# A change to a kernel

A Trainium2 kernel in raw Bass. Each change is traced through the code before it is run; then its result is given, and at the end why.

## The inputs

From the reference program:

~~~python
D_MODEL = 1024
BATCH = 1
SEQ = 512
DEPTH = 1
CHUNK = 64
Q_BLOCK = 128
HEAD_DIM = 64
N_DIFF_HEADS = 4
N_SB_HEADS = 8
DIFF_WIDTH = N_DIFF_HEADS * 2 * HEAD_DIM
SB_WIDTH = N_SB_HEADS * HEAD_DIM
MIX_WIDTH = DIFF_WIDTH + SB_WIDTH
IN_WIDTH = 3 * MIX_WIDTH
D_FF = 4 * D_MODEL
ROPE_THETA = 10000.0
NORM_EPS = 1e-6
N_MOD = 6
DEPTH_2 = 2
N_MIXERS = 2
EXPAND = 2
D_INNER = EXPAND * D_MODEL
CONV_WIDTH = 31
CONV_IN_PROJ = 3 * D_INNER
RET_HEADS = 4
RET_QK_DIM = D_MODEL // RET_HEADS
RET_V_DIM = D_INNER // RET_HEADS
RET_IN_PROJ = 2 * RET_HEADS * RET_QK_DIM + 2 * D_INNER
CHUNK_2 = 128
ROPE_BASE = 10000.0
EPS = 1e-6
N_CONV_LAYERS = (DEPTH_2 + 1) // 2
N_RET_LAYERS = DEPTH_2 // 2
_first_inputs = second_inputs
_narrow_inputs = second_inputs
M_HEADS = 8
M_DQK = 64
M_DV = 128
M_QK = M_HEADS * M_DQK
M_V = M_HEADS * M_DV
M_CONV = 4
S_HEADDIM = 64
S_INNER = D_MODEL
S_HEADS = S_INNER // S_HEADDIM
S_GROUPS = 4
S_STATE = 128
S_CONV = 4
D_FF_3 = 2752
FFN_CONV = 3
def setup_inputs(seed=0):
    out = dict(first_inputs(seed))
    for name, value in second_inputs(seed + 1).items():
        if name != "x":
            out[name + "_2"] = value
    for name, value in third_inputs(seed + 2).items():
        if name != "x":
            out[name + "_3"] = value
    return out
def setup_inputs(seed=0):
    import zlib
    import numpy as np
    out = dict(_drawn_inputs(seed))
    spreads = {}
    factors = {'mix_norm_g': 3.235, 'lambda_q1': 5.858, 'lambda_k2': 8.0, 'diff_subln_g': 4.43}
    for name, (base, spread) in spreads.items():
        noise = np.random.default_rng([zlib.crc32(name.encode()), seed]).standard_normal(out[name].shape)
        drawn = base * np.exp(spread * noise) if base else spread * noise
        out[name] = __import__('jax').numpy.asarray(drawn.astype(out[name].dtype))
    for name, factor in factors.items():
        out[name] = (out[name] * factor).astype(out[name].dtype)
    return out
~~~

## The kernel

This version passes the check below. Parts that the changes do not touch are left out, as marked.

~~~python
import math
from contextlib import ExitStack, contextmanager
import concourse.bass as bass
import numpy as np
from concourse import mybir
F32 = mybir.dt.float32
F32R = mybir.dt.float32r
I32 = mybir.dt.int32
ALU = mybir.AluOpType
ACT = mybir.ActivationFunctionType
AX_X = mybir.AxisListType.X
ds = bass.ds
P = 128
S = 512
NB = S // P
# ... lines 16 to 25 left out
M_HEADS, M_CONV = 8, 4
# ... lines 27 to 30 left out
CONST_SQ = ["ident", "ones", "rot", "diff_mask", "strict", "strict_neg", "neg_upper", "neg_ones", "causal_neg"]
def constants():
# ... lines 33 to 42 left out
    sq = {
        "ident": np.eye(P, dtype=f),
# ... lines 45 to 47 left out
        "strict": (row < col).astype(f),
# ... lines 49 to 53 left out
    squares = np.concatenate([sq[n] for n in CONST_SQ], 1)
# ... lines 55 to 80 left out
def col(st, name, c, rows=P):
# ... lines 82 to 135 left out
        before = meeting(nc, f"{name}{n}")
# ... lines 137 to 158 left out
def load_parts(nc, st, t):
# ... lines 160 to 167 left out
    moves, r, st.col0 = [], 0, {}
# ... lines 169 to 171 left out
        st.col0[name] = r
        full = n // P
        at = 0
# ... lines 175 to 220 left out
    def _(act):
# ... lines 222 to 227 left out
        for n, (name, h) in enumerate((("m_i_bias_3", M_HEADS), ("m_f_bias_3", M_HEADS),
# ... lines 229 to 235 left out
    def _(act):
        act.wait_ge(lam_done, 1)
        act.activation(st.small[:, 2:4], st.small[:, 0:2], ACT.Exp).then_inc(lam_done, 1)
# ... lines 239 to 242 left out
    def _(pe):
        pe.wait_ge(squares_in, 16)
        pe.wait_ge(x_in, 16)
        for c in range(KC):
            if c >= 4:
                pe.wait_ge(x_out, c - 3)
            for b in range(NB):
                mm = pe.transpose(st.PS[:, c % 4, b * P:(b + 1) * P], xt[:, b, c * P:(c + 1) * P], st.ident)
            mm.then_inc(xt_turned, 1)
    @columns.tensor
    def _(pe):
        pe.wait_ge(rows_in, 16 * len(moves))
        for s in range(8):
            mm = pe.transpose(st.PS[:, 4 + s // 4, (s % 4) * P:(s % 4) * P + used[s]],
                              rows[0:used[s], s, :], st.ident[0:used[s], 0:used[s]])
# ... lines 258 to 260 left out
    def _(dve):
# ... lines 262 to 264 left out
        for k, name in enumerate(("ident", "causal_neg", "strict_neg")):
            dve.tensor_copy(st.round_sq[:, k, :], st.sq[name])
# ... lines 267 to 271 left out
    def _(dve):
# ... lines 273 to 276 left out
        dve.tensor_reduce(st.small[:, 0:1], lam[:, 4, :], AX_X, ALU.add)
        dve.tensor_reduce(st.small[:, 1:2], lam[:, 5, :], AX_X, ALU.add).then_inc(lam_done, 1)
# ... lines 279 to 281 left out
        dve.tensor_scalar(st.neg_lam, st.small[:, 4:5], -LAMBDA_INIT, None, ALU.add)
        dve.tensor_scalar(st.subln, col(st, "diff_subln_g", 0), 1.0 - LAMBDA_INIT, None, ALU.mult)
    return part, columns, lam_part
def modulation_parts(nc, st, t, c_act):
# ... lines 286 to 342 left out
    def accumulate(dve, tile, even, odd):
        for k in range(KC):
# ... lines 345 to 347 left out
            else:
                dve.scalar_tensor_tensor(a, tile[:, k, :], silu_c[:, k:k + 1], a, ALU.mult, ALU.add)
# ... lines 350 to 361 left out
    def bias_and_gain(dve, a, b, norm, name):
        dve.tensor_tensor(st.mod[:, a:b], st.PS[:, 6, a:b],
                          st.params[:, st.col0["ada_b"] + a:st.col0["ada_b"] + b], ALU.add)
        dve.drain()
        g = st.params[:, st.col0[name]:st.col0[name] + KC]
        dve.scalar_tensor_tensor(st.gain[:, norm * KC:(norm + 1) * KC],
                                 st.mod[:, 24 * norm + 8:24 * norm + 16], 1.0, g, ALU.add, ALU.mult)
# ... lines 369 to 375 left out
    def _(dve):
        dve.drain()
        with dve.Fori(0, later // N) as i:
            for s in range(N):
# ... lines 380 to 383 left out
                dve.tensor_tensor(even.rearrange("p a n -> p (a n)"), even.rearrange("p a n -> p (a n)"), odd_sum, ALU.add)
# ... lines 385 to 398 left out
def norm_part(nc, st, name, src, width, eps, gain, shift=None, out=None, split=None, centre=False,
# ... lines 400 to 408 left out
    NSQ = 4
    TOTAL, SUMSQ = (st.PS[:, k, :] for k in banks)
    sq = scratch[:, 0:NSQ, :]
# ... lines 412 to 417 left out
    def _(pe):
# ... lines 419 to 425 left out
        for c in range(n):
            pe.wait_ge(squared, c + 1)
            pe.matmul(SUMSQ, st.ones, sq[:, c % NSQ, :], start=(c == 0), stop=(c == n - 1)).then_inc(added, 1)
    @part.scalar
    def _(act):
        act.drain()
        for c in range(n):
# ... lines 433 to 438 left out
            act.activation(sq[:, c % NSQ, :], src[c], ACT.Square).then_inc(squared, 1)
        act.wait_ge(added, n)
        act.activation(sq[:, 0, :], SUMSQ, ACT.Ln, bias=st.eps_col(eps), scale=1.0 / width)
        act.drain()
        act.activation(rstd, sq[:, 0, :], ACT.Exp, scale=-0.5).then_inc(rstd_in, 1)
# ... lines 444 to 462 left out
    def _(dve):
# ... lines 464 to 472 left out
        def lo(c):
            dve.wait_ge(hi_in, c + 1)
            dve.scalar_tensor_tensor(split[1][c], y[c], shift[c] if b_folded else 0.0,
                                     split[0][c].bitcast(F32), ALU.add, ALU.subtract).then_inc(lo_in, 1)
# ... lines 477 to 520 left out
        at = [q for q, ph in enumerate(self.phases) if ph.dve]
        return i * len(at) + (self.post0 + at.index(p) + 1)
    def staged_at(self, i, p):
        at = [q for q, ph in enumerate(self.phases) if ph.stages]
        return i * len(at) + (self.stage0 + at.index(p) + 1)
    def made_at(self, i, p):
        at = [q for q, ph in enumerate(self.phases) if ph.halves]
# ... lines 528 to 585 left out
        before = sum((g.base + q) % 2 == slot for q in range(p))
# ... lines 587 to 727 left out
def to_chunks(st, c0, func=ACT.Copy, scale=1.0, step=4):
# ... lines 729 to 744 left out
def add_to_x(st, gate=None, x_scale=1.0):
    def dve(e, acc, i, p):
        for b in range(2):
            x = st.X[:, ds(i * 4 + (2 * p + b), 1), :]
            a = acc[:, b:b + 1, :]
            if gate is not None:
                ins = e.scalar_tensor_tensor(x, a, gate[:, ds(i * 4 + (2 * p + b), 1)], x, ALU.mult, ALU.add)
            else:
                ins = e.scalar_tensor_tensor(x, x, x_scale, a, ALU.mult, ALU.add)
# ... lines 754 to 757 left out
def rope_part(nc, st, t):
# ... lines 759 to 766 left out
    def _(pe):
        for c in range(8):
            if c >= 4:
                pe.wait_ge(by_sin, c - 3)
            pe.matmul(st.PS[:, c % 4, :], st.sq["rot"], st.A[:, c, :], start=True, stop=True).then_inc(rotated, 1)
# ... lines 772 to 778 left out
    def _(dve):
        dve.wait_ge(tables_in, 16)
        for c in range(8):
# ... lines 782 to 785 left out
            dve.tensor_tensor(st.A[:, c, :], st.A[:, c, :], st.spare[:, 2 + c % 2, :], ALU.add).then_inc(done, 1)
            dve.drain()
    return part
def attention_part(nc, st):
    ctx = ExitStack()
    (scored, maxed, exped, weighted, turned, wt_copied, summed, squared, ss_in, rstd_in, head_out) = sems(
        nc, ctx, "diff", "scored maxed exped weighted turned wt_copied summed squared ss rstd head_out")
# ... lines 793 to 811 left out
    def _(pe):
        def scores(n):
            h, qb = divmod(n, NB)
            if n >= 1:
                pe.wait_ge(exped, n)
# ... lines 817 to 820 left out
        def turn(n):
# ... lines 822 to 827 left out
            for kb in range(qb + 1):
                mm = pe.transpose(TURNED[:, kb * P:(kb + 1) * P], E(n, 0)[:, kb * P:(kb + 1) * P], st.ident)
# ... lines 830 to 844 left out
        def logits(h):
# ... lines 846 to 848 left out
            for b in range(NB):
                mm = pe.matmul(area(Z, b), st.A[half, 16 + c, b * P:(b + 1) * P], st.A[half, 12 + c, b * P:S],
                               start=(b != 3), stop=True, skip_group_check=True)
            mm.then_inc(z_in, 1)
        def suffix_sums(h):
            pe.wait_ge(sp_in, h + 1)
            for b in range(NB):
                for i in range(b, NB):
                    pe.matmul(area(Z, b, i), st.sq["neg_upper"] if i == b else st.sq["neg_ones"],
                              area(SP, i), start=False, stop=False, skip_group_check=True)
                mm = pe.matmul(area(Z, b)[:, 0:P], st.ident_r, st.strict_neg_r,
                               start=False, stop=True, skip_group_check=True)
            mm.then_inc(suffixed, 1)
        def values(h):
# ... lines 863 to 866 left out
            for b in range(NB):
                mm = pe.matmul(S_OUT[half, b * P:S], st.A[:, 20 + b, h * 64:(h + 1) * 64], area(AW, b),
                               start=(b == 0), stop=(b == NB - 1), skip_group_check=True)
# ... lines 870 to 889 left out
    def _(act):
        def softplus(h):
# ... lines 892 to 896 left out
            act.activation(L, L, ACT.Exp, scale=-1.0)
            act.drain()
            act.activation(L, L, ACT.Ln, bias=1.0).then_inc(logged, 1)
        def attend(h):
# ... lines 901 to 903 left out
            act.activation(AW, Z, ACT.Exp).then_inc(a_in, 1)
# ... lines 905 to 907 left out
        def exps(n):
# ... lines 909 to 912 left out
            for m in range(2):
                act.activation(E(n, m)[:, 0:w], SCORES(m)[:, 0:w], ACT.Exp, bias=cols(n)[:, 2 + m:3 + m],
                               scale=scale, accum_out=cols(n)[:, 4 + m:5 + m])
            act.drain().then_inc(exped, 1)
# ... lines 917 to 925 left out
        def head_rstd(h):
# ... lines 927 to 931 left out
            act.activation(RSTD, LN, ACT.Exp, scale=-0.5).then_inc(rstd_in, 1)
# ... lines 933 to 951 left out
    def _(dve):
        def add_max(h):
# ... lines 954 to 956 left out
            dve.scalar_tensor_tensor(SP, Z, 0.0, L, ALU.max, ALU.add)
            dve.drain()
            for b in range(NB):
                ins = dve.tensor_tensor(area(SP, b)[:, 0:P], area(SP, b)[:, 0:P], st.sq["strict"], ALU.mult)
            dve.drain().then_inc(sp_in, 1)
        def maxima(n):
            dve.wait_ge(scored, n + 1)
            w = (n % NB + 1) * P
            for m in range(2):
                dve.tensor_tensor(SCORES(m)[:, w - P:w], SCORES(m)[:, w - P:w], st.sq["diff_mask"], ALU.add)
# ... lines 967 to 970 left out
        def weights(n):
            dve.wait_ge(exped, n + 1)
# ... lines 973 to 978 left out
            dve.scalar_tensor_tensor(E(n, 0)[:, 0:w], E(n, 1)[:, 0:w], cols(n)[:, 8:9], E(n, 0)[:, 0:w],
                                     ALU.mult, ALU.add).then_inc(weighted, 1)
# ... lines 981 to 994 left out
def rotary_parts(nc, st, t, memory_free, chunk_ready):
# ... lines 996 to 1011 left out
    def _(dve):
# ... lines 1013 to 1017 left out
        dve.tensor_scalar(turns, ang, 1.0 / (2.0 * math.pi), ROUND, ALU.mult, ALU.add)
        dve.drain()
        dve.tensor_scalar(turns, turns, -ROUND, None, ALU.add)
        for part in TWO_PI:
            dve.drain()
            dve.scalar_tensor_tensor(ang, turns, -part, ang, ALU.mult, ALU.add)
# ... lines 1024 to 1026 left out
    def _(dve):
# ... lines 1028 to 1030 left out
        dve.tensor_scalar(cos, cos, -2.0, 1.0, ALU.mult, ALU.add)
        dve.drain()
        for n in range(8):
# ... lines 1034 to 1041 left out
            dve.tensor_tensor(x2, R(2), R(3), ALU.add)
            dve.drain()
    return tables, sines, turn
def retention_part(nc, st, t):
# ... lines 1046 to 1049 left out
    W = lambda b: st.spare[:, 4 + b, :]
# ... lines 1051 to 1056 left out
    def _(pe):
        for h in range(RET_HEADS):
# ... lines 1059 to 1069 left out
            for e in range(4):
                for b in range(NB):
                    mm = pe.matmul(st.PS[:, 2 + e, b * P:S], st.A[:, 16 + 4 * b + h, e * P:(e + 1) * P],
                                   W(b)[:, 0:S - b * P], start=(b == 0), stop=(b == NB - 1), skip_group_check=True)
# ... lines 1074 to 1079 left out
    def _(act):
        for h in range(RET_HEADS):
# ... lines 1082 to 1089 left out
            act.activation(SQ(h)[1], SQ(h)[0], ACT.Exp, scale=-0.5).then_inc(rstd_in, 1)
    @part.vector
    def _(dve):
# ... lines 1093 to 1098 left out
        for h in range(RET_HEADS):
            for b in range(NB):
# ... lines 1101 to 1104 left out
                dve.tensor_tensor(W(b)[:, 0:S - b * P], st.PS[:, n % 2, 0:S - b * P],
# ... lines 1106 to 1110 left out
def heads_with_one(st):
    flat = st.A[:, 8:17, :].rearrange("p c n -> p (c n)")
    return flat[:, 0:NB * M_HEADS * (P + 1)].rearrange("p (b h n) -> p b h n", b=NB, h=M_HEADS)
# ... lines 1114 to 1117 left out
    return act
def gates_parts(nc, st, rows_ready):
    ctx = ExitStack()
    biased, logged, scanned, turned, m_ready, floor_in = sems(nc, ctx, "gates", "biased logged scanned turned m floor")
    hs = slice(0, M_HEADS)
    g_i, g_f, t1, t2, F, negM, floor, one = (st.A[hs, c, :] for c in range(24, 32))
    part, rest = Part(ctx), Part(ExitStack())
    @part.vector
    def _(dve):
        dve.memset(one, 1.0)
        dve.wait_ge(*rows_ready())
        dve.tensor_scalar(g_i, g_i, st.heads[hs, 0:1], None, ALU.add)
        dve.tensor_scalar(g_f, g_f, st.heads[hs, 1:2], None, ALU.add).then_inc(biased, 1)
        dve.wait_ge(logged, 1)
        dve.drain()
        dve.scalar_tensor_tensor(t2, g_f, 0.0, t1, ALU.min, ALU.subtract)
        dve.drain()
        dve.tensor_tensor_scan(F, one, t2, 0.0, ALU.mult, ALU.add)
        dve.drain()
        dve.tensor_tensor(g_i, g_i, F, ALU.subtract).then_inc(scanned, 1)
        dve.drain()
        dve.tensor_tensor_scan(t1, g_i, g_i, MASKED, ALU.max, ALU.max)
        dve.drain()
        dve.tensor_scalar(negM, t1, -1.0, None, ALU.mult)
        dve.tensor_tensor(t2, F, t1, ALU.add).then_inc(m_ready, 1)
    @rest.vector
    def _(dve):
        dve.drain()
        dve.memset(st.Bh[:, 0:2, :].bitcast(F32), 0.0)
        dve.memset(heads_with_one(st)[:, :, :, P], 1.0)
        dve.drain()
        dve.tensor_copy(st.Bh[hs, 0, :], negM)
        dve.drain()
        dve.tensor_tensor(st.Bh[hs, 1, :], negM, st.Bh[hs, 0, :].bitcast(F32), ALU.subtract)
        dve.wait_ge(turned, 1)
        dve.tensor_copy(st.cols[:, 0:16 * NB].rearrange("p (b n h) -> p n b h", b=NB, n=2),
                        st.PS[:, 6, 0:2 * NB * M_HEADS].rearrange("p (n b h) -> p n b h", n=2, b=NB))
    @part.scalar
    def _(act):
        act.wait_ge(biased, 1)
        act.activation(t1, g_f, ACT.Abs)
        act.drain()
        act.activation(t1, t1, ACT.Exp, scale=-1.0)
        act.drain()
        act.activation(t1, t1, ACT.Ln, bias=1.0).then_inc(logged, 1)
        act.wait_ge(m_ready, 1)
        act.activation(floor, t2, ACT.Exp, scale=-1.0).then_inc(floor_in, 1)
    @rest.tensor
    def _(pe):
        pe.wait_ge(scanned, 1)
        pe.wait_ge(floor_in, 1)
        for n, rows in enumerate((g_i, floor)):
            for b in range(NB):
                at = (n * NB + b) * M_HEADS
                mm = pe.transpose(st.PS[:, 6, at:at + M_HEADS], rows[:, b * P:(b + 1) * P], st.ident[hs, hs])
        mm.then_inc(turned, 1)
    return part, rest
def mlstm_part(nc, st):
    ctx = ExitStack()
    (scored, spread, exped, weighted, pv_done, kept, squared, measured, rstd_in, scaled, turned, head_out) = sems(
        nc, ctx, "ml", "scored spread exped weighted pv kept squared measured rstd scaled turned head_out")
    V = heads_with_one(st)
    W = lambda h, b: st.spare[:, 4 + 8 * (h % 2) + b, :]
    O = lambda h: st.A[:, 17 + h, :]
    negM = st.Bh[:, 0:2, :]
    SQ = lambda h, q: st.A[:, 25 + 2 * (h % 2), q * P:(q + 1) * P]
    table = lambda k: st.A[:, 26, 32 * k:32 * k + 32]
    SS, T, LN, R, FLOOR = (table(k) for k in range(5))
    at = lambda b: slice(b * P, S)
    pick = lambda h: st.ident_r[:, h:h + 1].to_broadcast([P, P])
    num = st.PS[:, 4:6, 0:2 * (P + 1)].rearrange("p c (a n) -> p c a n", a=2)
    GROUP = 4
    group = lambda a, g: a[:, NB * GROUP * g:NB * GROUP * (g + 1)]
    part = Part(ctx)
    @part.tensor
    def _(pe):
        def score(h, b):
            c, half = h // 2, slice(64 * (h % 2), 64 * (h % 2) + 64)
            n = NB * h + b
            if n >= 2:
# ... lines 1198 to 1208 stand in the diff
            pe.wait_ge(weighted, NB * (h + 1))
            for q in range(NB):
                for b in range(q + 1):
                    mm = pe.matmul(num[:, q // 2, q % 2, :], W(h, b)[:, q * P:(q + 1) * P], V[:, b, h, :],
                                   start=(b == 0), stop=(b == q))
            mm.then_inc(pv_done, 1)
        def turn(h):
            pe.wait_ge(scaled, h + 1)
            if h >= 2:
                pe.wait_ge(head_out, h - 1)
# ... lines 1219 to 1227 stand in the diff
                    turn(b - 1)
        values(M_HEADS - 1)
        for h in range(GROUP - 1, M_HEADS):
            turn(h)
    @part.scalar
    def _(act):
        def squares(h):
            act.wait_ge(kept, h + 1)
            if h >= 2:
                act.wait_ge(squared, h - 1)
            for q in range(NB):
                ins = act.activation(SQ(h, q), O(h)[:, q * P:(q + 1) * P], ACT.Square,
                                     accum_out=SS[:, NB * h + q:NB * h + q + 1])
            ins.then_inc(squared, 1)
        def rstd(g):
            act.wait_ge(measured, g + 1)
            act.activation(group(LN, g), group(LN, g), ACT.Ln)
            act.drain()
            act.activation(group(R, g), group(LN, g), ACT.Exp, scale=-0.5).then_inc(rstd_in, 1)
        def out(h):
            act.wait_ge(turned, h + 1)
            act.activation(O(h), st.PS[:, 6 + h % 2, :], ACT.Copy,
# ... lines 1250 to 1259 stand in the diff
                if h == M_HEADS - 1 and b >= 2:
                    out(b - 2)
            if h:
                squares(h - 1)
        squares(M_HEADS - 1)
        rstd(1)
        for h in range(2, M_HEADS):
            out(h)
    @part.vector
    def _(dve):
        def keep(h):
            dve.wait_ge(pv_done, h + 1)
            dve.tensor_copy(O(h).rearrange("p (c a n) -> p c a n", c=2, a=2), num[:, :, :, 0:P])
            cols = slice(NB * h, NB * h + NB)
            dve.tensor_scalar(T[:, cols].rearrange("p (c a) -> p c a", c=2), num[:, :, :, P], 1e-3, None, ALU.mult)
            dve.drain().then_inc(kept, 1)
        def measure(g):
            dve.wait_ge(squared, GROUP * (g + 1))
            dve.tensor_tensor(group(T, g), group(T, g), group(T, g), ALU.mult)
            dve.drain()
            dve.tensor_tensor(group(T, g), group(T, g), group(FLOOR, g), ALU.max)
            dve.drain()
            dve.scalar_tensor_tensor(group(LN, g), group(SS, g), 1.0 / P, group(T, g),
                                     ALU.mult, ALU.add).then_inc(measured, 1)
        def scale(h):
            dve.wait_ge(rstd_in, h // GROUP + 1)
            for q in range(NB):
                o = O(h)[:, q * P:(q + 1) * P]
                ins = dve.tensor_scalar(o, o, R[:, NB * h + q:NB * h + q + 1], None, ALU.mult)
            ins.then_inc(scaled, 1)
        floors = st.cols[:, 0:16 * NB].rearrange("p (b n) -> p n b", b=NB)[:, M_HEADS:2 * M_HEADS, :]
        dve.tensor_scalar(FLOOR.rearrange("p (h b) -> p h b", b=NB), floors, 1e12, 1e-3, ALU.min, ALU.mult)
# ... lines 1292 to 1308 stand in the diff
        measure(1)
        for h in range(GROUP, M_HEADS):
            scale(h)
    return part
CUMSUM_AT = [(1, 0), (2, 0), (3, 0), (2, 3 * P)]
def steps_parts(nc, st, rows_ready):
    ctx = ExitStack()
    biased, logged, rate_in, dt_in, summed, turned, free = sems(nc, ctx, "steps", "biased logged rate dt summed turned free")
    hs = slice(0, S_HEADS)
    y, t1, one, dt, a = (st.A[hs, c, :] for c in range(5))
    part, rest = Part(ctx), Part(ExitStack())
    @part.vector
    def _(dve):
        dve.drain().then_inc(free, 1)
        dve.memset(st.Bl[:, 1:8, :].bitcast(F32), 0.0)
        dve.wait_ge(*rows_ready())
        dve.memset(one, 1.0)
        dve.tensor_scalar(y, y, st.heads[hs, 2:3], None, ALU.add).then_inc(biased, 1)
        dve.wait_ge(logged, 1)
        dve.drain()
        dve.scalar_tensor_tensor(dt, y, 0.0, t1, ALU.max, ALU.add).then_inc(dt_in, 1)
        dve.wait_ge(rate_in, 1)
        dve.drain()
        dve.tensor_scalar(a, dt, st.heads[hs, 4:5], -1.0, ALU.mult, ALU.mult)
        dve.drain()
        for b, (c, at) in enumerate(CUMSUM_AT):
            n = S - b * P
            dve.tensor_tensor_scan(st.spare[hs, c, at:at + n], one[:, 0:n], a[:, b * P:S], 0.0, ALU.mult, ALU.add)
        dve.drain().then_inc(summed, 1)
        for b, (c, at) in enumerate(CUMSUM_AT):
            n = S - b * P
            dve.tensor_copy(st.Bl[hs, c, at:at + n], st.spare[hs, c, at:at + n])
        dve.drain()
        for b, (c, at) in enumerate(CUMSUM_AT):
            n = S - b * P
            dve.tensor_tensor(st.Bl[hs, c + 4, at:at + n], st.spare[hs, c, at:at + n],
                              st.Bl[hs, c, at:at + n].bitcast(F32), ALU.subtract)
    @rest.vector
    def _(dve):
        dve.wait_ge(turned, 1)
        dve.tensor_scalar(st.cols[:, 0:64], st.PS[:, 6, 0:64], -1.0, None, ALU.mult)
        dve.tensor_copy(st.cols[:, 64:128], st.PS[:, 7, 0:64])
    @part.scalar
    def _(act):
        act.wait_ge(free, 1)
        act.activation(st.heads[hs, 4:5], st.heads[hs, 3:4], ACT.Exp).then_inc(rate_in, 1)
        act.wait_ge(biased, 1)
        act.activation(t1, y, ACT.Abs)
        act.drain()
        act.activation(t1, t1, ACT.Exp, scale=-1.0)
        act.drain()
        act.activation(t1, t1, ACT.Ln, bias=1.0).then_inc(logged, 1)
    @rest.tensor
    def _(pe):
        pe.wait_ge(dt_in, 1)
        pe.wait_ge(summed, 1)
        for b, (c, at) in enumerate(CUMSUM_AT):
            pe.transpose(st.PS[:, 6, 16 * b:16 * b + 16], st.spare[hs, c, at:at + P], st.ident[hs, hs])
            mm = pe.transpose(st.PS[:, 7, 16 * b:16 * b + 16], dt[:, b * P:(b + 1) * P], st.ident[hs, hs])
        mm.then_inc(turned, 1)
    return part, rest
def mamba_inputs_part(nc, st):
    ctx = ExitStack()
    turned, scaled = sems(nc, ctx, "mx", "turned scaled")
    XT = st.A[:, 0:8, :].rearrange("p (b c) n -> p b (c n)", b=NB)
    part = Part(ctx)
    @part.tensor
    def _(pe):
        for c in range(8):
            if c >= 4:
                pe.wait_ge(scaled, c - 3)
            for b in range(NB):
                mm = pe.transpose(st.PS[:, c % 4, b * P:(b + 1) * P], st.A[:, 16 + c, b * P:(b + 1) * P], st.ident)
            mm.then_inc(turned, 1)
    @part.vector
    def _(dve):
        for c in range(8):
            dve.wait_ge(turned, c + 1)
            for b in range(NB):
                for r in range(2):
# ... lines 1389 to 1394 left out
def mamba_part(nc, st):
    ctx = ExitStack()
    cb_in, spread, exped, weighted, pv_done, pair_out = sems(nc, ctx, "mb", "cb spread exped weighted pv pair_out")
    XT = st.A[:, 0:8, :].rearrange("p (b c) n -> p b (c n)", b=NB)
    W = lambda h, b: st.spare[:, 4 * (h % 2) + b, :]
    at = lambda b: slice(b * P, S)
    R = S_HEADS // S_GROUPS
    pick = lambda h: st.ident_r[:, h:h + 1].to_broadcast([P, P])
    part = Part(ctx)
    @part.tensor
    def _(pe):
        def spread_sums(h, b):
            n = NB * h + b
            if n >= 2:
                pe.wait_ge(exped, n - 1)
            k, c0 = CUMSUM_AT[b]
            for half_of in range(2):
                pe.matmul(st.PS[:, 4 + n % 2, at(b)], pick(h),
                          st.Bl[:, k + 4 * half_of, c0:c0 + S - b * P],
                          start=(half_of == 0), stop=False, skip_group_check=True)
            pe.matmul(st.PS[:, 4 + n % 2, b * P:(b + 1) * P], st.ident_r, st.causal_neg_r,
                      start=False, stop=True, skip_group_check=True).then_inc(spread, 1)
        def values(h):
# ... lines 1418 to 1420 left out
            for b in range(NB):
                pe.wait_ge(weighted, NB * h + b + 1)
                mm = pe.matmul(st.PS[half, 6 + c % 2, at(b)], XT[:, b, h * 64:(h + 1) * 64], W(h, b)[:, at(b)],
                               start=(b == 0), stop=(b == NB - 1), skip_group_check=True)
# ... lines 1425 to 1442 left out
    def _(act):
        for h in range(S_HEADS):
            for b in range(NB):
                n = NB * h + b
                act.wait_ge(spread, n + 1)
                if h >= 2:
                    act.wait_ge(pv_done, h - 1)
                act.activation(W(h, b)[:, at(b)], st.PS[:, 4 + n % 2, at(b)], ACT.Exp,
                               bias=st.cols[:, 16 * b + h:16 * b + h + 1]).then_inc(exped, 1)
    @part.vector
    def _(dve):
        for h in range(S_HEADS):
            for b in range(NB):
                n = NB * h + b
                dve.wait_ge(cb_in, NB * (h // R) + b + 1)
                dve.wait_ge(exped, n + 1)
                dve.tensor_tensor(W(h, b)[:, at(b)], W(h, b)[:, at(b)], st.PS[:, b, at(b)],
                                  ALU.mult).then_inc(weighted, 1)
            for c in [h // 2 - 1] if h and h % 2 == 0 else [h // 2] if h == S_HEADS - 1 else []:
                dve.wait_ge(pv_done, 2 * c + 2)
                dve.scalar_tensor_tensor(st.A[:, 16 + c, :], st.A[:, 16 + c, :], st.skip[:, c:c + 1],
                                         st.PS[:, 6 + c % 2, :], ALU.mult, ALU.add).then_inc(pair_out, 1)
    return part
def group_norm_part(nc, st, src, gain, hi, lo, src_ready):
# ... lines 1467 to 1478 left out
    def _(act):
# ... lines 1480 to 1486 left out
        for g in range(S_GROUPS):
            act.activation(SQ(2 * g), SQ(2 * g), ACT.Exp, scale=-0.5).then_inc(rstd_in, 1)
# ... lines 1489 to 1502 left out
def store_part(nc, st, out):
# ... lines 1504 to 1508 left out
    def _(pe):
        for b in range(NB):
            for c in range(KC):
                mm = pe.transpose(st.PS[:, 2 * b + c // 4, (c % 4) * P:(c % 4 + 1) * P],
                                  st.X[:, c, b * P:(b + 1) * P], st.ident)
# ... lines 1514 to 1533 left out
def short_conv(st, e, out, acc, taps, weight, rows):
    for back in range(taps):
        for b, m in enumerate(rows):
# ... lines 1537 to 1539 left out
            else:
                ins = e.scalar_tensor_tensor(out[0:m, b, back:S], acc[0:m, b, 0:S - back], w,
                                             out[0:m, b, back:S], ALU.mult, ALU.add)
# ... lines 1543 to 1545 left out
def param(st, name, c, m=P):
    return st.params[0:m, ds(c + st.col0[name], 1)]
def conv_tiles(st, w, rhs, n, col0, dst, name, bias, taps, first=0):
# ... lines 1549 to 1557 left out
def conv_module_steps(nc, st, w, rhs):
# ... lines 1559 to 1603 left out
    def add_products(e, i, p):
# ... lines 1605 to 1608 left out
        for half in (p % 3,) if not isinstance(i, int) or i < 4 else (0, 1):
# ... lines 1610 to 1612 left out
            for k in range(1, BESIDE // 2) if half == 0 else range(BESIDE // 2, BESIDE):
                ins = e.tensor_tensor(pool_sum, pool_sum, PROD[k], ALU.add)
# ... lines 1615 to 1619 left out
    def conv(e, i, p):
        h = p // 3
        for k in range(BESIDE + 2, CONV_K):
            for b in range(2):
# ... lines 1624 to 1626 left out
                e.scalar_tensor_tensor(s, U[:, b, k:k + S], wts[:, k, b:b + 1], s, ALU.mult, ALU.add)
# ... lines 1628 to 1631 left out
        e.tensor_tensor(halfway, sums[:, 0:2, :], pool_sum, ALU.add)
        e.drain()
        e.tensor_tensor(st.A[:, ds(i * 4 + 2 * h, 2), :], halfway, sums[:, 2:4, :], ALU.add).then_inc(summed, 2)
# ... lines 1635 to 1648 left out
def gated_ffn_steps(nc, st, t, H, B, first_ready):
# ... lines 1650 to 1652 left out
    def pair(g, j0, rounds, width, ready):
# ... lines 1654 to 1665 left out
        def product(e, acc, i, p):
# ... lines 1667 to 1670 left out
            for b, m in enumerate(rows):
                e.scalar_tensor_tensor(at(val, b, m), at(val, b, m), param(st, "fvb", chunk(i, b), m),
                                       at(gate, b, m), ALU.add, ALU.mult)
# ... lines 1674 to 1698 left out
def program(nc, t, out, stop=None):
    ctx = ExitStack()
    st = Store()
# ... lines 1702 to 1705 left out
    with ctx:
        base = -(-nc.sbuf_base // 32) * 32
        st.Bh, st.Bl = sb("Bh", [P, KC, S], F32R), sb("Bl", [P, KC, S], F32R)
        st.spare = nc.alloc_sbuf_tensor_at("spare", [P, 2 * KC, S], F32, offset=base)
        assert nc.sbuf_base >= base + 2 * KC * S * 4
        st.X = sb("X", [P, KC, S])
        st.A = sb("A", [P, 32, S])
        st.raw = sb("raw", [P, 8, S])
        st.Wh, st.Wl = sb("Wh", [P, SLOTS, KC, TW], F32R), sb("Wl", [P, SLOTS, KC, TW], F32R)
        st.Hh, st.Hl = sb("Hh", [P, KC, S], F32R), sb("Hl", [P, KC, S], F32R)
        st.params = sb("params", [P, 8 * P])
        st.squares = sb("squares", [P, len(CONST_SQ), P])
        st.round_sq = sb("round_sq", [P, 3, P], F32R)
        st.ident_r, st.causal_neg_r, st.strict_neg_r = (st.round_sq[:, k, :] for k in range(3))
        st.small = sb("small", [P, 16])
        st.cols = sb("cols", [P, 128])
        mod = sb("mod", [P, 64])
        st.heads = sb("heads", [16, 8])
        st.skip = sb("skip", [P, 8])
        st.inv_freq = sb("inv_freq", [P, 1])
        misc = sb("misc", [P, 8])
        st.extra = sb("extra", [P, 2, S])
        st.PS = ctx.enter_context(nc.psum_tensor("PS", [P, 8, S], F32))
        st.mod, st.gain = mod[:, 0:48], mod[:, 48:64]
        st.neg_lam, st.subln = misc[:, 0:1], misc[:, 1:2]
        st.eps = {1e-6: misc[:, 2:3], 1e-5: misc[:, 3:4]}
        st.eps_col = lambda e: st.eps[e]
        st.sq = {n: st.squares[:, k, :] for k, n in enumerate(CONST_SQ)}
        st.ident, st.ones = st.sq["ident"], st.sq["ones"]
        st.raw_slot = lambda s: st.raw[:, 4 * s:4 * s + 4, :].rearrange("p c (h n) -> p (c h) n", h=2)
        st.stage = st.A[:, 28:32, :].rearrange("p (s b) n -> p s b n", s=2)
        A = lambda a, n: chunks(st.A, a, n)
        X = chunks(st.X, 0, KC)
        H, B = (st.Hh, st.Hl), (st.Bh, st.Bl)
# ... lines 1740 to 1745 left out
        def first_steps():
# ... lines 1747 to 1753 left out
            sq = tiles(w_in, H, 2, 1536, act=to_chunks(st, 12, scale=0.125))
            for n, seg in enumerate((dq_dk, dv, sq)):
                seg.beside_load = lambda sp, i, p, n=n: load_later(sp, i + n + (n > 0), p)
            return (load, mod_products, columns, mod_rest), [
                norm1, mod_later, dq_dk, dv, sq,
# ... lines 1759 to 1801 left out
        at_z = at_i + 2 * M_HEADS
# ... lines 1803 to 1810 left out
        def third_steps():
# ... lines 1812 to 1836 left out
            i_rows, f_rows = (
                tiles(w3, H, 1, at_i + n * M_HEADS, width=M_HEADS, act=rows_to(24 + n, M_HEADS), order="gate",
# ... lines 1839 to 1863 left out
        def fifth_steps():
# ... lines 1865 to 1867 left out
            def merge(e, s, acc, i, p):
                e.tensor_tensor(s, acc, st.A[:, ds(i * 4 + 2 * p, 2), :], ALU.mult)
                e.drain()
                return e.tensor_tensor(s, s, st.A[:, ds(i * 4 + (8 + 2 * p), 2), :], ALU.add)
# ... lines 1872 to 1885 left out
        at = next(n for n, s in enumerate(steps) if isinstance(s, Part) and "sync" in s.programs) + 2
# ... lines 1887 to 1905 left out
~~~

## The check

Each version is built for the chip and then run in the instruction-level simulator with its race detector on. The run must end, and the outputs must be finite and agree with the reference within bounds. A version can fail by a data race, a semaphore race, a deadlock, NaN or inf, wrong values, a read of memory that it has not written, or a refusal by the build. The simulator fills memory that was never written with NaN and refuses most reads of bytes that still belong to an earlier tile.

## Change 1, to the kernel above

~~~diff
--- before.py
+++ after.py
@@ -1198,11 +1198,13 @@
                 pe.wait_ge(weighted, n - 1)
             pe.matmul(st.PS[:, n % 2, at(b)], st.A[half, 4 + c, b * P:(b + 1) * P],
                       st.A[half, c, at(b)], start=True, stop=True).then_inc(scored, 1)
+        def spread_floor(h):
+            if h >= 2:
+                pe.wait_ge(exped, NB * (h - 1))
             for half_of in range(2):
-                pe.matmul(st.PS[:, 2 + n % 2, at(b)], pick(h), negM[:, half_of, at(b)], start=(half_of == 0),
-                          stop=False, skip_group_check=True)
-            pe.matmul(st.PS[:, 2 + n % 2, b * P:(b + 1) * P], st.ident_r, st.causal_neg_r,
-                      start=False, stop=True, skip_group_check=True).then_inc(spread, 1)
+                mm = pe.matmul(st.PS[:, 2 + h % 2, :], pick(h), negM[:, half_of, :], start=(half_of == 0),
+                               stop=(half_of == 1))
+            mm.then_inc(spread, 1)
         def values(h):
             if h:
                 pe.wait_ge(kept, h)
@@ -1219,9 +1221,12 @@
             for q in range(NB):
                 mm = pe.transpose(st.PS[:, 6 + h % 2, q * P:(q + 1) * P], O(h)[:, q * P:(q + 1) * P], st.ident)
             mm.then_inc(turned, 1)
+        spread_floor(0)
         for h in range(M_HEADS):
             for b in range(NB):
                 score(h, b)
+                if b == 0 and h + 1 < M_HEADS:
+                    spread_floor(h + 1)
                 if b == 1 and h:
                     values(h - 1)
                 if h == M_HEADS - 1 and b:
@@ -1250,10 +1255,10 @@
                            scale=col(st, "m_norm_g_3", h)).then_inc(head_out, 1)
         for h in range(M_HEADS):
             for b in range(NB):
-                act.wait_ge(spread, NB * h + b + 1)
+                act.wait_ge(spread, h + 1)
                 if h >= 2:
                     act.wait_ge(pv_done, h - 1)
-                act.activation(W(h, b)[:, at(b)], st.PS[:, 2 + (NB * h + b) % 2, at(b)], ACT.Exp,
+                act.activation(W(h, b)[:, at(b)], st.PS[:, 2 + h % 2, at(b)], ACT.Exp,
                                bias=st.cols[:, 16 * b + h:16 * b + h + 1]).then_inc(exped, 1)
                 if h == GROUP + 1 and b == 1:
                     rstd(0)
@@ -1292,17 +1297,27 @@
         dve.drain()
         dve.tensor_tensor(FLOOR, FLOOR, FLOOR, ALU.mult)
         dve.drain()
+        causal = st.A[:, 28, 0:P]
+        dve.tensor_tensor(causal, st.sq["strict"], st.ident, ALU.add)
+        dve.drain()
+        def cut(h, b):
+            dve.wait_ge(exped, NB * h + b + 1)
+            w = W(h, b)[:, b * P:(b + 1) * P]
+            dve.scalar_tensor_tensor(w, w, 1.0, causal, ALU.min, ALU.mult)
         for h in range(M_HEADS):
+            if h == GROUP + 1:
+                measure(0)
+            cut(h, 0)
             for b in range(NB):
                 n = NB * h + b
+                if b + 1 < NB:
+                    cut(h, b + 1)
+                dve.drain()
                 dve.wait_ge(scored, n + 1)
-                dve.wait_ge(exped, n + 1)
                 dve.scalar_tensor_tensor(W(h, b)[:, at(b)], st.PS[:, n % 2, at(b)], 0.125, W(h, b)[:, at(b)],
                                          ALU.mult, ALU.mult).then_inc(weighted, 1)
                 if b == 1 and h:
                     keep(h - 1)
-                    if h == GROUP + 1:
-                        measure(0)
                 if h == GROUP + 2:
                     scale(b)
         keep(M_HEADS - 1)
~~~

### Trace

1. Hunks, in order.
   - PE `score`: loses its two `negM` matmuls and the `causal_neg_r` matmul. The new `spread_floor(h)` writes all of bank `2 + h % 2`, waits on `exped`, and increments `spread` once a head.
   - PE loop: `spread_floor(0)` comes first, and `spread_floor(h + 1)` follows `score(h, 0)`.
   - ACT: waits `spread >= h + 1` and reads bank `2 + h % 2`.
   - DVE: builds `causal` in `st.A[:, 28, 0:P]`. `cut` clamps and masks the diagonal block of `W(h, b)`. `measure(0)` moves ahead of head 5, and a `drain` is added in each trip.

2. Banks 2 and 3, write against read. `spread_floor(h)` for h >= 2 has `pe.wait_ge(exped, NB * (h - 1))`. For h=2 that is 4, so head 0's four reads of bank 2 are finished. For h=3 it is 8, covering heads 0 and 1. For h=7 it is 24, covering heads 0 to 5, and head 5 was the last reader of bank 3. Heads 0 and 1 need no wait within the part. While head h is read from bank `2 + h % 2`, PE writes only the other bank. Scores stay in banks 0 and 1, `num` in 4 and 5, and turns in 6 and 7. No collision arises here.

3. Accumulation. The two matmuls use `start=(half_of == 0)` and `stop=(half_of == 1)` over the same 512 fp32 columns, exactly one 2 KiB bank. The Trainium skill's PSUM page says the first flag clears the bank's bits, and a later matmul without it adds where the bit is set. The result is hi + lo of `negM` row h on all 128 partitions. Every column is written, so each `at(b)` read of 512, 384, 256 or 128 columns lands on written data. No other group opens in that bank before stop, so dropping `skip_group_check` does no harm.

4. Are the operands of the early `spread_floor(0)` ready? `Bh` slots 0 and 1 are zeroed in full and then filled on `hs` by `rest.vector`. The removed code also read `negM` straight after a `score(0, 0)` that had no wait, because `if n >= 2` skips it. The hand-over between parts is in lines left out, and the read is not moved across any printed wait. W uses spare slots 4–7 and 12–15, so slots 0 and 1 hold their values throughout.

5. Semaphore counts. `spread` now totals 8, and the waits run 1 to 8 with PE the only incrementer. `exped` totals 32, all from ACT. `cut(7, 3)` waits for 32. PE's largest wait on it is 24. Each threshold has one ordered source, so no ambiguous meeting is found.

6. Mask algebra. W holds the key s on partitions and the query t on columns. `strict` is `row < col`; adding `ident` gives 1 where row <= col, which is the causal set. The unmasked exponent is `negM[t] + cols[s]`. For s <= t, `negM` is minus a running maximum that includes s, so it is at most 0 apart from rounding. The clamp at 1.0 therefore leaves valid entries alone.
   For s > t the exponent may be positive, and a strong forget decay across 127 rows could reach infinity. `min(inf, 1.0)` gives 1, and multiplication by 0 gives 0. No inf times zero is formed, because the min comes first. Columns past the diagonal block are all later queries and need no mask. The values match.

7. Storage for `causal`. Within this part the A chunks used are 0–7 for q and k, 8–16 for `V`, 17–24 for `O`, 25 and 27 for `SQ`, and 26 for the tables. Chunk 28 is untouched. Its earlier content is `F`, read in the gates only by DVE; ACT there touches `t1`, `t2`, `g_f` and `floor`, and PE reads `g_i` and `floor`.
   Does `st.stage = st.A[:, 28:32, :]` clash? Stage users are in lines left out. The gates already write chunks 28–31 on a few partitions, and nothing printed stages during this part. No conflict is shown. `strict` and `ident` are distinct SBUF constants starting at partition 0, the same quadrant, and a drain follows the write.

8. DVE hazards on W. At h, b=0 the order is `cut(h,0)`, `cut(h,1)`, drain, then the multiply of `W(h,0)`. At b=1: `cut(h,2)`, drain, multiply `W(h,1)`, whose cut was drained already. At b=3 there is no cut; `cut(h,3)` came at b=2 before that trip's drain. Each read after write has a drain between. Each cut follows `exped` for its own tile, so ACT's write is finished. ACT reuses `W(h)` two heads later through `pv_done`, which PE raises only after `weighted`, itself raised after the drained cuts. Each cut's in-place operands are identical patterns of 128 fp32 columns.

9. Deadlock: DVE now needs exp(h, b+1) before weighting (h, b). Does that exp need the weighting? It needs `spread >= h + 1`, issued during head h-1 after `score(h-1, 0)`, and `pv_done >= h - 1`, from `values(h-2)` in PE's head h-1. That one needs `kept` h-2 and weighting through head h-2. None depends on head h. For h=0, `spread_floor(0)` is PE's first work.

10. PE blocking in `spread_floor(h + 1)`. At head 1 it needs exped 4; head 0's exps need only `spread` 1. At head 6 it needs exped 24, all of head 5's exps. Between exp(5,1) and exp(5,2) ACT runs `rstd(0)`, needing `measured` 1. DVE now supplies it before `cut(5, 0)`. `measure(0)` waits `squared >= 4`; `squares(3)` follows ACT's head 4 and needs `kept >= 4`, from `keep(3)` at DVE's head 4, b=1. It is thus satisfiable. In the old place, `cut(5, 2)` would have waited for exp(5,2) behind `rstd(0)`; the move removes that cycle.

11. Does moving `measure(0)` touch unfinished tables? It uses T, SS, FLOOR and LN columns 0–15, heads 0–3. `keep(4)` writes T columns 16–19. `keep(3)` ended with a drain, so T is complete.

12. Last head. After exp(7,2) ACT runs `out(0)`, needing `turned` 1. PE raises it in `turn(0)` after `score(7,1)` and `values(6)`. `score(7,1)`, n=29, needs weighted 28; `values(6)` needs weighted 28 and kept 6; `turn(0)` needs `scaled` 1 from DVE's head 6. All are finished before DVE's head 7. Thus exp(7,3) arrives and `cut(7,3)` passes at b=2. `score(7,2)` needs weighted 29, given by trip b=0; `score(7,3)` needs 30, given by b=1, whose `cut(7,2)` needs only exp(7,2). `turn(2)` needs `head_out` 1 from `out(0)`. The chain closes.

13. Legality. `scalar_tensor_tensor` with min then mult has two SBUF inputs, both starting at partition 0. `tensor_tensor` add is ordinary. The moving operand is 512 columns, the limit the Trainium skill gives in its TensorE page.

14. Weighing. No certain fault was found. The riskiest new access is the clamp over unmasked exponentials, closed by `ALU.min` before `ALU.mult`; next is `causal` in chunk 28, free in every printed line of the part. The residual risk is a left-out user of the stage area, or an objection to an intermediate infinity. The forecast is a pass.

Verdict before the run: it passes the check (chance of passing: 83 in 100).

### Result

The version passed the check. It also gave the right result on a Trainium2 chip.

## Why change 1 passed

A near version deadlocked:

~~~text
DeadlockException: Deadlock detected!
simulate(): machine quiescent with 23 timeline(s) still parked — deadlock:
  Core 0: DVE waits for ACT, ACT waits for DVE.
  The program has branches, so an instruction said to be still to come may never run.
  Core 0: DVE is stuck at I-14978 (TensorScalarPtr, kernel.py:1306): ml_exped (Sem111) is 22 and must be >= 23. ACT I-13978 (Activation, kernel.py:1261) would add 1, but comes 5 instructions after I-13973, where ACT is stuck; 9 more instructions would add to it.
  Core 0: ACT is stuck at I-13973 (Activation, kernel.py:1249): ml_measured (Sem106) is 0 and must be >= 1. DVE I-14991 (TensorScalarPtr, kernel.py:1287) would add 1, but co
~~~

From that version to this one:

~~~diff
--- before.py
+++ after.py
@@ -1306,4 +1306,6 @@
             dve.scalar_tensor_tensor(w, w, 1.0, causal, ALU.min, ALU.mult)
         for h in range(M_HEADS):
+            if h == GROUP + 1:
+                measure(0)
             cut(h, 0)
             for b in range(NB):
@@ -1317,6 +1319,4 @@
                 if b == 1 and h:
                     keep(h - 1)
-                    if h == GROUP + 1:
-                        measure(0)
                 if h == GROUP + 2:
                     scale(b)
~~~

The riskiest place is head 5. ACT issues `rstd(0)` after exp(5,1) and before exp(5,2), and it waits for `measured` 1. DVE now looks one tile ahead: at h=5, b=1 it runs `cut(5, 2)`, which waits for `exped` 4·5+2+1 = 23, while exp(5,1) brings it only to 22.

In the near version `measure(0)` stood after `keep(h - 1)` at b=1, behind that cut. The message shows this cycle: DVE stuck with `ml_exped` 22 needing 23, ACT stuck with `ml_measured` 0 needing 1. Here `measure(0)` precedes `cut(h, 0)` at `h == GROUP + 1`. It needs `squared` 4, from `squares(3)` after ACT's head 4, which needs `keep(3)` at DVE's head 4, b=1. Nothing in head 5 is needed.

The kernel before the change kept `measure(0)` at b=1 safely, because DVE there waited only for `exped` 22, which exp(5,1) supplies before `rstd(0)`.

The values hold because valid exponents are at most 0 apart from rounding, and `ALU.min` bounds the others before the zero mask. The deciding rule comes from the code: each queue meets its waits in program order. The message confirms it.

The trace in hindsight. The forecast was right. Step 10 decided it: it placed `rstd(0)` between exp(5,1) and exp(5,2), and said of the old place that `cut(5, 2)` "would have waited for exp(5,2) behind `rstd(0)`", the cycle the near run reports. Its counts recompute, as do the 28, 29 and 30 of step 12 and the 32 of step 5. Step 4 (hand-over of `Bh`) and step 7 (users of `st.stage`) rested partly on left-out lines; the simulator pass found no race there, and the chip run gave the right result. The doubt in step 14 about an intermediate infinity did not fail the check; whether one occurs for these inputs is not shown.

To carry over. When a change makes one engine wait for a later product of another, list what the producer waits for before making it, and check that the consumer signals that before its new wait.
